# A change to a kernel

A Trainium2 kernel in raw Bass. Each change is traced through the code before it is run; then its result is given, and at the end why.

## The inputs

From the reference program:

~~~python
D_MODEL = 1024
BATCH = 1
SEQ = 512
DEPTH = 1
DEC_BATCH = 8
DEC_SEQ = 16
PAST_LEN = 512
CHUNK = 64
N_MEM = 256
EPS = 1e-6
GDN_HEADS = 4
GDN_DK = 128
GDN_DV = 128
GDN_CONV = 4
GDN_QK = GDN_HEADS * GDN_DK
GDN_V = GDN_HEADS * GDN_DV
GDN_CONV_DIM = 2 * GDN_QK + GDN_V
SC_DIM = 256
SC_GROUPS = 4
SC_CONV = 3
SB_HEADS = 4
SB_DH = 64
SB_W = SB_HEADS * SB_DH
SB_BLOCK = 128
D_MIX = GDN_V + SC_DIM + SB_W
IN_SIZES = (GDN_QK, GDN_QK, GDN_V, GDN_V, GDN_HEADS, GDN_HEADS,
            SC_DIM, SC_DIM, SC_DIM, SB_W, SB_W, SB_W)
D_IN = 2 * GDN_QK + 2 * GDN_V + 2 * GDN_HEADS + 3 * SC_DIM + 3 * SB_W
MEM_HEADS = 4
MEM_DH = 128
MEM_W = MEM_HEADS * MEM_DH
D_FF = 2816
FFN_CONV = 3
kernel_name = "hybrid_streaming_encoder_step"
F32 = jnp.float32
~~~

The reference program's inputs, by name, type and shape:

~~~text
x_prompt: float32 [1, 512, 1024]
x_sample: float32 [8, 16, 1024]
mem_prompt: float32 [1, 256, 1024]
state_gdn: float32 [1, 8, 4, 128, 128]
cache_gdn_conv: float32 [1, 8, 3, 1536]
cache_sc_conv: float32 [1, 8, 2, 256]
cache_sb_k: float32 [1, 8, 512, 4, 64]
cache_sb_v: float32 [1, 8, 512, 4, 64]
cache_mem_k: float32 [1, 8, 256, 4, 128]
cache_mem_v: float32 [1, 8, 256, 4, 128]
cache_ffn_conv: float32 [1, 8, 2, 2816]
norm_mix_g: float32 [1, 1024]
w_in: float32 [1, 1024, 3592]
gdn_conv_w: float32 [1, 4, 1536]
gdn_A_log: float32 [1, 4]
gdn_dt_bias: float32 [1, 4]
gdn_norm_g: float32 [1, 128]
sc_conv_w: float32 [1, 3, 256]
sc_norm_g: float32 [1, 256]
sb_norm_g: float32 [1, 256]
w_mix_out: float32 [1, 1024, 1024]
norm_mem_g: float32 [1, 1024]
mem_in_norm_g: float32 [1, 1024]
w_mq: float32 [1, 1024, 512]
w_mk: float32 [1, 1024, 512]
w_mv: float32 [1, 1024, 512]
mq_norm_g: float32 [1, 128]
mk_norm_g: float32 [1, 128]
w_mo: float32 [1, 512, 1024]
norm_ffn_g: float32 [1, 1024]
w_gate: float32 [1, 1024, 2816]
w_up: float32 [1, 1024, 2816]
ffn_conv_w: float32 [1, 3, 2816]
w_down: float32 [1, 2816, 1024]
~~~

## The kernel

This version passes the check below. Parts that the changes do not touch are left out, as marked.

~~~python
import concourse.bass as bass
from concourse import mybir
from contextlib import ExitStack
import math
F32 = mybir.dt.float32
F32R = mybir.dt.float32r
ALU = mybir.AluOpType
ACT = mybir.ActivationFunctionType
AX = mybir.AxisListType
P = 128
D_MODEL, SEQ, DEC_BATCH, DEC_SEQ, PAST_LEN = 1024, 512, 8, 16, 512
KD = D_MODEL // P
TOK = SEQ + DEC_BATCH * DEC_SEQ
PT = SEQ // P
NT = TOK // P
HALF = TOK // 2
N_MEM, EPS = 256, 1e-6
HEADS, DK = 4, 128
GDN_DIM = 3 * HEADS * DK
SC_DIM, SB_W, SB_DH = 256, 256, 64
# ... lines 21 to 27 left out
RMAX = 14.0
# ... lines 29 to 43 left out
EARLY = 1152
# ... lines 45 to 50 left out
CQ = R3 + 16 * TOK * 4
KT = CQ + 2 * TOK * 4
YB = KT + 2 * TOK * 4
TILE = 2048
# ... lines 55 to 61 left out
def hybrid_step(nc, A, O):
    ctx = ExitStack()
    with ctx:
        at_r5 = [R5]
        def at(name, shape, offset, dt=F32):
            return nc.alloc_sbuf_tensor_at(name, shape, dt, offset=offset)
# ... lines 68 to 76 left out
        def spread(ap, axis, shape):
            return ap.unsqueeze(axis).to_broadcast(shape)
# ... lines 79 to 82 left out
        scr = [at(f"scr{n}", [P, HEADS, P], R0 + 2048 * n) for n in range(10)]
# ... lines 84 to 89 left out
        SLOT = (EARLY, EARLY + 4096, EARLY + 8192, MEMV - 4096, RF, RF + 4096,
# ... lines 91 to 93 left out
        qbl = at("qbl", [P, 2, DEC_BATCH, 32], EARLY + 12288)
        ovs = [at(f"ovs{n}", [P, P], EARLY + 14336 + 512 * n) for n in range(2)]
        XT = [at(f"XT{n}", [P, HEADS, P], EARLY + TILE * n) for n in range(NT)]
        qkD = [at(f"qkD{n}", [P, HEADS, P], EARLY + TILE * (NT + n) if n < 2 else RF + TILE * (n - 2)) for n in range(NT)]
        LT = [at(f"LT{n}", [P, HEADS, P], R5 + TILE * n) for n in range(NT)]
        BT = TILE // 2
        XTb = [at(f"XTb{n}", [P, HEADS, BLOCK], R0 + TILE * (1, 1, 3, 3, 5)[n] + BT * (n % 2)) for n in range(NT)]
        Xb = [at(f"Xb{n}", [P, HEADS, BLOCK], MEMV - 4096 + BT * n if n < PT else R0 + TILE * 5 + BT) for n in range(NT)]
        lmb = [at(f"lmb{n}", [P, HEADS, BLOCK], MEMV + BT * n if n < PT else CQ + BT * (n - PT)) for n in range(LM_RING)]
        stS = at("stS", [P, DEC_BATCH, HEADS, P], R1 + 20480)
        stP = [at(f"stP{n}", [P, HEADS, P], R1 + 20480 + 16384 + 2048 * n) for n in range(2)]
        mkraw = [at(f"mkraw{n}", [P, 2, 512], R1 + 12288 + 4096 * n if n < 7 else EARLY) for n in range(DEC_BATCH)]
        kmT = [at(f"kmT{n}", [P, HEADS, N_MEM], EARLY + 4096 * n if n < 3 else R5 + 3328 + 4096 * (n - 3) if n < 5
                  else R1 + 4096 * (n - 5)) for n in range(DEC_BATCH)]
# ... lines 108 to 121 stand in the diff
        wraw = [at(f"wraw{n}", [P, BLK], R2 + BLK * 4 * n) for n in range(3)]
        wlo = [at(f"wlo{n}", [P, BLK], R2 + BLK * 4 * n, F32R) for n in range(3)]
        whi_gate = at("whi_gate", [P, BLK], EARLY + 4096, F32R)
        whi = [at(f"whi{n}", [P, BLK], R2 + BLK * 4 * (3 + n), F32R) for n in range(2)]
        qkvz = at("qkvz", [P, 16, TOK], R3)
        cq = at("cq", [P, 2, TOK], CQ)
# ... lines 128 to 131 left out
        sqx = [at(f"sqx{n}", [P, 2, TOK], EARLY + 5120 * n) for n in range(3)]
# ... lines 133 to 135 left out
        mrow = [at(f"mrow{n}", [P, D_MODEL], CQ + 4096 * n) for n in range(2)]
# ... lines 137 to 174 left out
        ident = keep("ident", [P, P])
        ones = keep("ones", [P, P])
        uptri = keep("uptri", [P, P])
        up16 = keep("up16", [P, P])
        same16 = keep("same16", [P, P])
# ... lines 180 to 211 left out
        beta = keep("beta", [P, NT, HEADS])
        gdec = keep("gdec", [P, NT, HEADS])
        gtmp = keep("gtmp", [P, 4, NT, HEADS])
        gcs = keep("gcs", [P, NT, 4, HEADS])
        lnr = keep("lnr", [P, NT, HEADS, 2])
        pick = keep("pick", [P, 64])
        ratio = keep("ratio", [P, NT, HEADS])
        gown = keep("gown", [P, HEADS, DEC_BATCH])
        kdec = keep("kdec", [P, NT, HEADS])
        bege = keep("bege", [P, NT, HEADS])
        etot = keep("etot", [P, NT, HEADS])
        etotS = keep("etotS", [P, HEADS, DEC_BATCH])
# ... lines 224 to 230 left out
        bank = [ctx.enter_context(nc.psum_tensor(f"bank{b}", [P, 512], F32)) for b in range(8)]
        bank_full = [sem(f"bank_full{b}") for b in range(8)]
        bank_free = [sem(f"bank_free{b}") for b in range(8)]
        w_loaded = [sem(f"w_loaded{n}") for n in range(3)]
        s = {n: sem(n) for n in (
# ... lines 236 to 242 stand in the diff
            "max_ready", "prob_ready", "om_hi", "qz_ready", "ffn_conv", "ffn_silu", "ahi_ready",
            "alo_ready", "out_sb", "out_mk", "out_mv", "out_rows", "out_frows", "out_pstate", "out_sstate",
            "quarters", "s_raw", "s_hi", "s_lo", *[f"t{n}_{k}" for n in ("raw", "hi", "lo") for k in ("gate", "up")],
            "rows_kept", "rows_back", "tap_ready", "out_y", "dve_chain", "act_chain", "pool_chain")}
        def flat(t):
            return t[:, :, :].rearrange("p a b -> p (a b)")
        def quad(b):
            return bank[b][:, :].rearrange("p (a b) -> p a b", a=4)
# ... lines 251 to 267 left out
        def tri(i):
            return uptri if i < PT else up16
# ... lines 270 to 280 left out
        def filled(eng, key):
            b, n = use[key]
            eng.wait_ge(bank_full[b], n)
            return b
        def evacuated(eng, key):
            b, n = use[key]
            eng.wait_ge(bank_free[b], n)
# ... lines 288 to 311 left out
        def cols(w, c0, n=256):
            blocks.append((w[:, c0:c0 + n].rearrange("(k p) c -> p k c", p=P), KD, n))
            return len(blocks) - 1
        def rows(w, k0, nk, c0):
            blocks.append((w[k0 * P:(k0 + nk) * P, c0:c0 + 512].rearrange("(k p) c -> p k c", p=P), nk, 512))
            return len(blocks) - 1
        B_CK = [rows(A["w_in"], k, 4, CKCOL) for k in (0, 4)]
        B_CQ = cols(A["w_in"], SCOL + 3 * SC_DIM)
        B_SC, B_SX = [cols(A["w_in"], SCOL + SC_DIM * n) for n in (1, 2)]
        B_QKV = [cols(A["w_in"], 256 * n) for n in range(6)]
        B_Z = [cols(A["w_in"], 256 * n) for n in (6, 7)]
        B_SB = cols(A["w_in"], SCOL)
        B_OUT = [[rows(A["w_mix_out"], k, 4, 512 * h) for k in (4, 0)] for h in range(2)]
        B_MK = [rows(A["w_mk"], k, 4, 0) for k in (0, 4)]
        B_MQ = [cols(A["w_mq"], 256 * n) for n in range(2)]
        B_MV = [rows(A["w_mv"], k, 4, 0) for k in (0, 4)]
        B_MO = [[rows(A["w_mo"], 0, 4, 512 * h)] for h in range(2)]
        B_GU = [(cols(A["w_gate"], 256 * n), cols(A["w_up"], 256 * n)) for n in range(FT // 2)]
        B_DN = [[rows(A["w_down"], k, min(4, FT - k), 512 * h) for k in range(0, FT, 4)] for h in range(2)]
# ... lines 331 to 336 stand in the diff
                return whi_gate[:, :].rearrange("p (k c) -> p k c", k=nk)
            return t[i % len(t)][:, 0:nk * n].rearrange("p (k c) -> p k c", k=nk)
        NI = 20
# ... lines 340 to 342 left out
        GN = (4, 5, 6, 7, 0, 1, 2, 3)
        UNITS = [(name, i, c, h) for name, i in [("sC", B_SC), ("sx", B_SX)] + [(("qkv", n), b) for n, b in enumerate(B_QKV)]
                 for c in range(2) for h in range(2)]
        EVENTS = NI + 3
# ... lines 347 to 359 left out
        def _(pe):
            T = nc.tensor
            def take(key, long=False, at=None):
                at = "long" if long else at or ring[0]
                b = rings[at][ring_at[at] % len(rings[at])]
                ring_at[at] += 1
                turns[b] += 1
                use[key] = (b, turns[b])
                if turns[b] > 1:
                    pe.wait_ge(bank_free[b], turns[b] - 1)
                return b
            def done(ins, key):
                ins.then_inc(bank_full[use[key][0]], 1)
            def step(ins, key):
# ... lines 374 to 425 left out
            def fill():
                unit(*next(fills), at="few")
# ... lines 428 to 656 left out
            for u, (name, i, c, h) in enumerate(UNITS):
# ... lines 658 to 675 left out
                    turn_values(back)
                if valued is not None:
                    values(valued)
# ... lines 679 to 694 stand in the diff
                    b = take((name, i))
                    for h in range(HEADS):
# ... lines 697 to 720 stand in the diff
                if n < len(LM_ORDER):
                    l, i = LM_ORDER[n]
                    pe.wait_ge(s["lm_ready"], n + 1)
# ... lines 724 to 1106 left out
        def _(sp):
            D = sp.dma_start
            def load_w(i):
                if i >= 3:
                    passed(sp, i - 3)
                D(wv(wraw, i), blocks[i][0]).then_inc(w_loaded[i % 3], 16)
            D(gains[:, :, :], A["gains"]).then_inc(s["gains_loaded"], 16)
            D(wv(wraw, 0)[:, 0:2, :], blocks[0][0][:, 0:2, :]).then_inc(s["w_first"], 16)
            for p in range(X_PARTS):
                if p == 1:
                    D(wv(wraw, 0)[:, 2:4, :], blocks[0][0][:, 2:4, :]).then_inc(w_loaded[0], 16)
                D(xT[:, 2 * p:2 * p + 2, :], A["xT"][:, 2 * p:2 * p + 2, :]).then_inc(s[f"x_loaded{p}"], 16)
            load_w(1)
            D(lanes[:, :], A["lanes"]).then_inc(s["small_loaded"], 16)
            load_w(2)
            D(mrow[0][:, :], A["mem_prompt"][0:P, :]).then_inc(s["mrow_loaded"], 16)
            D(mrow[1][:, :], A["mem_prompt"][P:2 * P, :]).then_inc(s["mrow_loaded"], 16)
            def load_mem_k(bt):
                D(kmT[bt][:, :, :], A["cache_mem_k"][bt]).then_inc(s[f"k_cache_loaded{bt}"], 16)
            def load_k(bt):
                D(kTs[bt][:, :, :], A["cache_sb_k"][bt]).then_inc(s[f"k_cache_loaded{bt}"], 16)
            def load_v(bt):
                D(vraw[bt][:, :, :], A["cache_sb_v"][bt].rearrange("(j p) c -> p j c", p=P)).then_inc(s[f"v_cache_loaded{bt}"], 16)
            for i in range(3, B_OUT[0][0]):
# ... lines 1131 to 1141 left out
                if i == B_QKV[3]:
                    for x in range(2):
                        filled(sp, ("z", N_S + x, 1))
                        for bt in (4 + 2 * x, 5 + 2 * x):
                            load_k(bt)
                if i == B_QKV[4]:
                    for x in range(2):
                        filled(sp, ("ov", N_S + x))
                        for bt in (4 + 2 * x, 5 + 2 * x):
                            load_v(bt)
                if i == B_QKV[1]:
                    for t in range(NT):
                        evacuated(sp, ("ck", 0, t))
                    for col, name in ((0, "sb_k"), (256, "sb_v")):
                        D(O["p_" + name].rearrange("(t p) c -> p t c", p=P), ckv[:, 0:PT, col:col + 256])\
                            .then_inc(s["out_sb"], 16)
                        D(O["s_" + name], ckv[:, PT, col:col + 256]).then_inc(s["out_sb"], 16)
# ... lines 1159 to 1166 stand in the diff
            load_w(B_OUT[1][0])
            filled(sp, ("o", PT - 1))
            evacuated(sp, ("dS", PT - 1))
            D(xres[:, 0:PT, :], A["x_prompt"].rearrange("(t p) c -> p t c", p=P)).then_inc(s["xres_loaded"], 16)
            D(xres[:, PT, :], A["x_sample"]).then_inc(s["xres_loaded"], 16)
            D(O["p_gdn_state"].rearrange("h k v -> k h v"), stP[(PT - 1) % 2][:, :, :]).then_inc(s["out_pstate"], 16)
            for h in range(HEADS):
                for g in range(2):
                    evacuated(sp, ("dSs", h, g))
            for bt in range(DEC_BATCH):
                D(O["s_gdn_state"][bt].rearrange("h k v -> k h v"), stS[:, bt, :, :]).then_inc(s["out_sstate"], 16)
            D(memT[:, :, :], A["memT"]).then_inc(s["memT_loaded"], 16)
            load_mem_k(2)
            load_w(B_OUT[1][1])
            sp.wait_ge(s["ylo_ready"], 8)
            D(gmem[:, :], A["norm_mem_g"].partition_broadcast(P)).then_inc(s["gm_loaded"], 16)
            D(flanes[:, :], A["flanes"]).then_inc(s["f_loaded"], 16)
            for bt in (3, 4):
                load_mem_k(bt)
            for i in range(B_MK[0], B_MO[0][0] + 1):
                load_w(i)
                if i == B_MQ[1]:
                    D(gffn[:, :], A["norm_ffn_g"].partition_broadcast(P)).then_inc(s["gm_loaded"], 16)
                    for t in range(2):
                        evacuated(sp, ("mk", 0, t))
                    D(O["p_mem_k"].rearrange("(t p) c -> p t c", p=P), mkout[:, :, :]).then_inc(s["out_mk"], 16)
# ... lines 1193 to 1208 left out
            D(O["p_mem_v"].rearrange("(t p) c -> p t c", p=P), memv[:, :, :]).then_inc(s["out_mv"], 16)
# ... lines 1210 to 1212 left out
            for i in range(B_GU[0][1], B_DN[0][0] + 2):
                if i == B_GU[1][1]:
# ... lines 1215 to 1217 left out
                    D(kept, xres[:, :, :]).then_inc(s["rows_kept"], 16)
                load_w(i)
            sp.wait_ge(s["ffn_conv"], FT)
            D(O["ffn_conv"], fcst[:, :, :]).then_inc(s["out_frows"], 16)
            for i in range(B_DN[0][0] + 2, NB):
                load_w(i)
                if i == B_DN[0][0] + 2:
                    passed(sp, ("dn", 0, LEAD - 1))
                    sp.wait_ge(s["rows_kept"], 16)
                    D(xres[:, :, :], kept).then_inc(s["rows_back"], 16)
            for half in range(2):
                for t in range(NT):
# ... lines 1230 to 1232 left out
                    D(dst, xres[:, t, c]).then_inc(s["out_y"], 16)
            for name, n in (("out_sb", 4), ("out_mk", 1), ("out_mv", 1), ("out_rows", 2), ("out_frows", 1),
                            ("out_pstate", 1), ("out_sstate", DEC_BATCH), ("out_y", 2 * NT)):
                sp.wait_ge(s[name], 16 * n)
        @block.gpsimd
        def _(pool):
            G = nc.gpsimd
            chain = [0]
            def link(ins):
                chain[0] += 1
                ins.then_inc(s["pool_chain"], 1)
                pool.wait_ge(s["pool_chain"], chain[0])
# ... lines 1245 to 1247 left out
            G.memset(ones[:, :], 1.0).then_inc(s["ones_ready"], 1)
# ... lines 1249 to 1259 left out
            G.tensor_tensor(add4[:, :], add4[:, :], ident[:, 96:104], ALU.add).then_inc(s["add4_ready"], 1)
# ... lines 1261 to 1302 left out
            for l in range(LEVELS):
                up = lmask[:, l + 1, :] if l < LEVELS - 1 else uptri[:, :]
                link(G.tensor_tensor(lmask[:, l, :], up, lmask[:, l, :], ALU.subtract))
            link(G.tensor_copy(lmask[lower, 0:LEVELS - 1, upper], lmask[lower, 0:LEVELS - 1, lower]))
            link(G.tensor_copy(bident[upper, :], ident[upper, upper]))
            link(G.tensor_copy(bident[lower, :], ident[lower, lower]))
            link(G.tensor_tensor(newi[:, 0:P], same16[:, :], up16[:, :], ALU.subtract))
            for q in range(1, 8):
                link(G.tensor_tensor(newi[:, 0:16], newi[:, 0:16], newi[:, 16 * q:16 * q + 16], ALU.add))
            link(G.tensor_copy(newm[0:64, 96:112], newi[0:64, 0:16]))
            link(G.tensor_copy(newm[64:P, 112:128], newi[64:P, 0:16]))
            G.tensor_scalar(newi[:, :], newm[:, :], -1.0, 1.0, ALU.mult, ALU.add).then_inc(s["consts"], 1)
            past = [n for n in range(NI) if not is_sample(n)]
            for n in past:
                evacuated(pool, ("z", n, 0))
                for t, v in ((att_a, 0.0), (att_m, 1.0)):
                    own = t[n % DEEP][:, 512:640]
                    ins = sel(out=own, in_=own, compare_op=ALU.is_ge, fill=v, base=-1, pattern=[[-1, P]], channel_multiplier=1)
                ins.then_inc(s["past_ready"], 1)
            def decays(i):
# ... lines 1323 to 1359 stand in the diff
                level_mask(n)
                if n == 15:
                    for j in range(NT):
# ... lines 1363 to 1367 left out
            for i in B_OUT[0]:
                cut_lo(i)
            evacuated(pool, ("vn", PT))
            for h in range(HEADS):
                if h >= 2:
                    filled(pool, ("dSs", h - 2, 1))
                G.tensor_tensor(vmask[h % 2][:, :, :], spread(smp_vn[:, h, :], 1, [P, DEC_BATCH, P]),
                                spread(own8[:, :], 2, [P, DEC_BATCH, P]), ALU.mult).then_inc(s["vm_ready"], 1)
# ... lines 1376 to 1391 left out
            def weight_sums(kind, j):
# ... lines 1393 to 1397 left out
                G.tensor_tensor(corner(w, 0, 1), corner(w, 1, 1), corner(w, 0, 1), ALU.subtract).then_inc(s["traw_" + kind], 1)
                pool.wait_ge(s["traw_" + kind], 2 * seventh(kind, j) - 1)
                link(G.tensor_tensor(t[:, 1], corner(w, 1, 1), t[:, 0], ALU.subtract))
                G.tensor_tensor(t[:, 2], corner(w, 1, 0), t[:, 1], ALU.subtract).then_inc(s["traw_" + kind], 1)
# ... lines 1402 to 1406 left out
        def _(act_e):
# ... lines 1408 to 1410 left out
            def link(ins):
                chain[0] += 1
                ins.then_inc(s["act_chain"], 1)
                e.wait_ge(s["act_chain"], chain[0])
# ... lines 1415 to 1427 left out
            def rstd(col, n=1, width=D_MODEL, sem="rstd_ready"):
                link(V(stat[:, 1, col:col + n], stat[:, 0, col:col + n], ACT.Ln, bias=epsc[:, :], scale=1.0 / width))
                V(stat[:, 2, col:col + n], stat[:, 1, col:col + n], ACT.Exp, scale=-0.5).then_inc(s[sem], 1)
# ... lines 1431 to 1438 left out
            def token_hi(p):
                e.wait_ge(s[f"x_loaded{p}"], 16)
                for k in (2 * p, 2 * p + 1):
                    V(xhi[:, k, :], xT[:, k, :], ACT.Copy, scale=gains[:, 0, k:k + 1]).then_inc(s["xhi_ready"], 1)
# ... lines 1443 to 1463 left out
            V(rx[:, :], rx[:, :], ACT.Exp, scale=-0.5).then_inc(s["rx_ready"], 1)
# ... lines 1465 to 1470 left out
            for t in range(NT):
                b = filled(e, ("ck", 0, t))
                V(ckv[:, t, :], bank[b][:, :], ACT.Copy, scale=rcol[:, t:t + 1]).then_inc(bank_free[b], 1)
# ... lines 1474 to 1499 left out
            scale = SB_DH ** -0.5
            def sb_in(n):
# ... lines 1502 to 1509 left out
                for g, (c0, c1) in enumerate(((640 - w, 640),) if kind == "p" else ((0, 512), (512, 640))):
# ... lines 1511 to 1513 left out
                    V(att_m[n % DEEP][:, c0:c1], z, ACT.Sigmoid, scale=-scale).then_inc(bank_free[b], 1)
# ... lines 1515 to 1592 left out
                if u == SUMS_AT:
                    to_sbuf(sumrow, [("l2", h) for h in range(2)])
            cut_hi(B_Z[1])
            z_out(0)
# ... lines 1597 to 1610 stand in the diff
            link(V(gtmp[:, 1], gtmp[:, 3], ACT.Abs))
            link(V(gtmp[:, 1], gtmp[:, 1], ACT.Exp, scale=-1.0))
            V(gtmp[:, 1], gtmp[:, 1], ACT.Ln, bias=ones[:, 0:1])
            V(nA[:, :], alog[:, :], ACT.Exp).then_inc(s["gates_act"], 1)
# ... lines 1615 to 1626 stand in the diff
                for g in range(2):
# ... lines 1628 to 1649 stand in the diff
                if i == 3:
                    cut_hi(B_SB)
            cut_hi(B_OUT[0][0])
            for n, (l, i) in enumerate(LM_ORDER):
# ... lines 1654 to 1667 left out
            for i in range(PT):
                b = filled(e, ("Y", LEVELS - 1, i))
                V(Xb[i][lower, :, :], packed(b)[lower, :, :], ACT.Copy, scale=-1.0).then_inc(bank_free[b], 1)
# ... lines 1671 to 1682 left out
            def vn_part(i):
                b = filled(e, ("vn", i))
                V((smp_vn if i == PT else scr[8 + i % 2])[:, :, :], quad(b), ACT.Copy).then_inc(bank_free[b], 1)
            def o_part(i):
                b = filled(e, ("o", i) if i < PT else ("oT", 0))
                V(qkvz[:, 0:HEADS, i * P:(i + 1) * P], quad(b), ACT.Copy).then_inc(bank_free[b], 1)
            def group_rms(n):
                if n >= 2:
                    e.wait_ge(s["y_ready"], n - 1)
                for h in range(2):
                    b = filled(e, ("gn", n, h))
                    V(rG[n % 2][:, h * HALF:(h + 1) * HALF], bank[b][:, 0:HALF], ACT.Ln, bias=epsc[:, :],
                      scale=1.0 / (DK if GN[n] < 4 else SB_DH)).then_inc(bank_free[b], 1)
                evacuated(e, ("gn", n, 1))
                V(rG[n % 2][:, :], rG[n % 2][:, :], ACT.Exp, scale=-0.5).then_inc(s["rf_ready"], 1)
# ... lines 1698 to 1703 left out
            for i in range(PT):
# ... lines 1705 to 1711 left out
                elif i == 1:
                    b = filled(e, ("o", PT))
                    V(smp_o[:, :, :], quad(b), ACT.Copy).then_inc(bank_free[b], 1)
# ... lines 1715 to 1763 left out
            for t in range(2):
                b = filled(e, ("memkT", t))
                V(memkT[:, :, t * P:(t + 1) * P], quad(b), ACT.Copy).then_inc(bank_free[b], 1)
# ... lines 1767 to 1773 left out
            V(qscale[:, 1], qscale[:, 0], ACT.Exp, scale=-0.5).then_inc(s["qroot_ready"], 1)
# ... lines 1775 to 1792 left out
            def om_part(i):
                b = filled(e, ("om", i))
                V(omhi[:, :, i * P:(i + 1) * P], quad(b), ACT.Copy).then_inc(s["om_hi"], 1)
# ... lines 1796 to 1821 left out
            V(oms[:, :, :], quad(b), ACT.Copy).then_inc(bank_free[b], 1)
# ... lines 1823 to 1841 left out
            def first_tap(ct):
# ... lines 1843 to 1849 left out
                V(out[:, SEQ:TOK].rearrange("p (b t) -> p b t", b=DEC_BATCH), conv_s(t)[:, :, first:first + DEC_SEQ],
                  ACT.Copy, scale=w).then_inc(s["tap_ready"], 1)
# ... lines 1852 to 1905 left out
        def _(dve):
            V = nc.vector
            chain = [0]
            def link(ins):
                chain[0] += 1
                ins.then_inc(s["dve_chain"], 1)
                dve.wait_ge(s["dve_chain"], chain[0])
# ... lines 1913 to 1932 left out
            def hidden_lo(k):
                dve.wait_ge(s["hhi_ready"], k + 1)
                V.tensor_tensor(hlo[:, k, :], xT[:, k, :], hhi[:, k, :].bitcast(F32), ALU.subtract).then_inc(s["hlo_ready"], 1)
            def token_lo(k):
                dve.wait_ge(s["xhi_ready"], k + 1)
                V.scalar_tensor_tensor(out=xlo[:, k, :], in0=xT[:, k, :], scalar=gains[:, 0, k:k + 1],
                                       in1=xhi[:, k, :].bitcast(F32), op0=ALU.mult, op1=ALU.subtract).then_inc(s["xlo_ready"], 1)
# ... lines 1940 to 2050 left out
            def weights(n):
# ... lines 2052 to 2066 left out
                link(V.tensor_tensor_scan(mr, mr, ones[:, 0:1].to_broadcast([P, w]), 1.0, ALU.mult, ALU.mult))
                V.tensor_tensor(a[:, 640 - w:640], a[:, 640 - w:640], m[:, 641 - w:641], ALU.mult)\
                    .then_inc(s["A_ready"], 1)
            def beta_decay():
                dve.wait_ge(s["gates_act"], 2)
                link(V.tensor_scalar(gtmp[:, 0], gtmp[:, 0], 1.0, None, ALU.add))
                V.reciprocal(beta[:, :, :], gtmp[:, 0])
                link(V.tensor_scalar(gtmp[:, 2], gtmp[:, 3], 0.0, None, ALU.max))
                link(V.tensor_tensor(gtmp[:, 2], gtmp[:, 2], gtmp[:, 1], ALU.add))
                link(V.scalar_tensor_tensor(out=gdec[:, :, :], in0=gtmp[:, 2], scalar=-1.0,
                                            in1=spread(nA[:, :], 1, [P, NT, HEADS]), op0=ALU.mult, op1=ALU.mult))
                V.tensor_tensor(gown[:, :, :], spread(gdec[:, PT, :], 2, [P, HEADS, DEC_BATCH]),
                                spread(own8[:, :], 1, [P, HEADS, DEC_BATCH]), ALU.mult).then_inc(s["gates"], 1)
            def log_norms():
                evacuated(dve, ("norms", 0))
# ... lines 2082 to 2090 stand in the diff
                    cut_lo(i + 1)
                if u == 1:
                    b = filled(dve, ("gates", 2))
                    V.tensor_copy(flat(gba), bank[b][:, 0:8 * NT]).then_inc(bank_free[b], 1)
                    evacuated(dve, ("gates", 2))
                    V.tensor_tensor(gtmp[:, 3], gba[:, :, 4:8], spread(dtb[:, :], 1, [P, NT, HEADS]), ALU.add)\
                        .then_inc(s["gates_act"], 1)
# ... lines 2098 to 2101 left out
                if u in EVENT_AT and EVENT_AT[u] < NI:
                    weights(EVENT_AT[u])
                if h == 1 and ct >= 1:
                    silu(ct - 1)
            cut_lo(B_Z[1])
# ... lines 2107 to 2159 stand in the diff
                    cut_lo(B_SB)
                if i >= 1:
                    turn_blocks(i - 1)
            def vk_part(i):
                b = filled(dve, ("Vt", i))
                slots = (smp_v, smp_kb, smp_kd) if i == PT else (scr[i % 2], scr[2 + i % 2], scr[4 + i % 2])
                if 2 <= i < PT:
                    filled(dve, ("dS", i - 2))
                V.tensor_tensor(slots[0][:, :, :], quad(b), spread(beta[:, i, :], 2, [P, HEADS, P]), ALU.mult)\
                    .then_inc(bank_free[b], 1)
                b = filled(dve, ("Kt", i))
                V.tensor_tensor(slots[1][:, :, :], quad(b), spread(bege[:, i, :], 2, [P, HEADS, P]), ALU.mult)\
                    .then_inc(s["kd_ready"], 1)
                V.tensor_tensor(slots[2][:, :, :], quad(b), spread(kdec[:, i, :], 2, [P, HEADS, P]), ALU.mult)\
                    .then_inc(bank_free[b], 1)
            for n, (l, i) in enumerate(LM_ORDER):
# ... lines 2176 to 2182 left out
                if l < last_level(i):
                    V.tensor_tensor(XTb[i][:, :, :], XTb[i][:, :, :], packed(b), ALU.subtract).then_inc(bank_free[b], 1)
# ... lines 2185 to 2226 left out
            for i in range(PT):
                b = filled(dve, ("dS", i))
                if i == 0:
                    V.tensor_copy(stP[0][:, :, :], quad(b)).then_inc(bank_free[b], 1)
# ... lines 2231 to 2257 left out
            def add_res(name, half, t):
                b = filled(dve, (name, half, t))
                c = slice(512 * half, 512 * half + 512)
                V.tensor_tensor(xres[:, t, c], xres[:, t, c], bank[b][:, :], ALU.add).then_inc(bank_free[b], 1)
# ... lines 2262 to 2323 left out
            def om_part(i):
# ... lines 2325 to 2327 left out
                V.tensor_tensor(omlo[:, :, c], quad(b), omhi[:, :, c].bitcast(F32), ALU.subtract).then_inc(bank_free[b], 1)
# ... lines 2329 to 2384 left out
            def act_lo(n):
# ... lines 2386 to 2388 left out
                V.tensor_tensor(lo, act[:, k, :], hi.bitcast(F32), ALU.subtract).then_inc(s["alo_ready"], 1)
            def token_sums():
# ... lines 2391 to 2403 left out
                V.tensor_tensor(raw[3], x(0, 1), raw[1], ALU.subtract).then_inc(s["s_raw"], 4)
# ... lines 2405 to 2409 left out
            def weight_sums(kind, j):
# ... lines 2411 to 2417 left out
                V.tensor_tensor(corner(w, 0, 1), corner(w, 1, 1), corner(w, 0, 1), ALU.subtract).then_inc(s["traw_" + kind], 1)
                dve.wait_ge(s["traw_" + kind], 2 * seventh(kind, j) - 1)
                link(V.tensor_tensor(t[:, 1], corner(w, 1, 1), t[:, 0], ALU.subtract))
                V.tensor_tensor(t[:, 2], corner(w, 1, 0), t[:, 1], ALU.subtract).then_inc(s["traw_" + kind], 1)
# ... lines 2422 to 2561 left out
def _rows(a, first):
# ... lines 2563 to 2565 left out
def kernel(**inputs):
# ... lines 2567 to 2573 left out
    for name, a in given.items():
        arrays[f"in_{name}"] = _np.ascontiguousarray(a)
        A[name] = nc.dram_tensor(f"in_{name}", a.shape, F32, kind="ExternalInput").ap()
# ... lines 2577 to 2586 left out
~~~

## The check

Each version is built for the chip and then run in the instruction-level simulator with its race detector on. The run must end, and the outputs must be finite and agree with the reference within bounds. A version can fail by a data race, a semaphore race, a deadlock, NaN or inf, wrong values, a read of memory that it has not written, or a refusal by the build. The simulator fills memory that was never written with NaN and refuses most reads of bytes that still belong to an earlier tile.

## Change 1, to the kernel above

~~~diff
--- before.py
+++ after.py
@@ -108,14 +108,14 @@
         vmask = [at(f"vmask{n}", [P, DEC_BATCH, P], R5 + 4096 * n) for n in range(2)]
         apart_q, apart_w = [at("apart_q", [P, 2, HEADS, P], R1), at("apart_w", [P, 2, HEADS, P], R1 + 2 * TILE)]
         smp_vn, smp_o = [at(f"smp{n}", [P, HEADS, P], R1 + TILE * (4 + n)) for n in range(2)]
-        rsrc = [[at(f"rsrc{n}{m}", [P, HEADS, P], CQ + TILE * (2 * n + m)) for m in range(2)] for n in range(2)]
+        rowb = [[at(f"rowb{n}{m}", [P, HEADS, P], CQ + TILE * (2 * n + m)) for m in range(2)] for n in range(2)]
+        rowcopy = at("rowcopy", [P, P], EARLY)
         sqG = [at(f"sqG{n}", [P, TOK], CQ + TOK * 4 * n) for n in range(2)]
         rG = [at(f"rG{n}", [P, TOK], KT + TOK * 4 * n) for n in range(2)]
         mxhi = at("mxhi", [P, KD, TOK], R3 + 4 * TOK * 4, F32R)
         mxlo = at("mxlo", [P, KD, TOK], R1, F32R)
         sqA = [at(f"sqA{n}", [P, TOK], EARLY + 2560 * n if n < 4 else RF + 2560 * (n - 4) if n < 7 else SLOT[3]) for n in range(8)]
         sumrow = at("sumrow", [P, TOK], EARLY + 4 * 2560)
-        qdiag = [at(f"qdiag{n}", [P, HEADS, P], EARLY + TILE * n) for n in range(2)]
         gT = at("gT", [P, TOK], YB)
         sqM = [at(f"sqM{n}", [P, TOK], R3 + 30720 + 2560 * n) for n in range(HEADS)]
         qrow = at("qrow", [P, TOK], R3 + 30720 + 2560 * HEADS)
@@ -236,7 +236,7 @@
             "eps_ready", "ident_ready", "consts", "small_loaded", "gains_loaded", "w_first", "w_first_lo", *[f"x_loaded{n}" for n in range(X_PARTS)], "ones_ready", "xhi_ready", "xlo_ready", "sqx_ready", "sqs_ready", "rx_ready",
             "hf_ready", "hhi_ready", "hlo_ready", "mrow_loaded", "memT_loaded", "mem_hi", "mem_lo", "mk_rstd", "pz_ready", "rstd_ready", "xn_ready", "h_hi_ready",
             "w_hi_ready", "w_lo_ready", "w_lo_dve", "w8_ready", "add4_ready", "kstep", "conv_done", "cq_zeros", "sig_ready", "silu_done", "sq_ready",
-            "l2_ready", "ratio_act", "ratio_ready", "decay_row", "decay_src", "beta_src", "gates", "gates_act", "dif_ready", "dt_ready", "dtu_ready", "small_exp",
+            "l2_ready", "ratio_act", "ratio_ready", "gates", "gates_act", "rows_out", *[f"{k}_rows{n}" for k in ("decay", "step") for n in range(2)], "dif_ready", "dt_ready", "dtu_ready", "er_ready", "small_exp",
             "lt_ready", "xt0_ready", "xb_ready", "xt_zero", "lb_ready", "lm_ready", "kd_ready", *[f"v_cache_loaded{n}" for n in range(DEC_BATCH)],
             *[f"k_cache_loaded{n}" for n in range(DEC_BATCH)], "yb_ready", "apart_zero", "apart_ready", "A_ready", "q_blocks", "past_ready", "st_loaded", "vm_ready", "sqf_ready", "rf_ready", "y_ready",
             "yhi_ready", "ylo_ready", "xres_loaded", "gm_loaded", "f_loaded", "qroot_ready", "qscale_ready",
@@ -331,6 +331,11 @@
         NB = len(blocks)
         SEVEN_BLOCKS = {gu_block(kind, j): (kind, j) for kind in SEVEN for j in SEVEN[kind]}
         kept = nc.dram_tensor("kept_rows", (P, NT, D_MODEL), F32).ap()
+        ROWS = 84
+        rows_kept_dram = nc.dram_tensor("token_rows", (ROWS * P,), F32).ap()
+        def token_rows(kind, i):
+            r = 64 + HEADS * i if kind == "step" else HEADS * i if i < PT else 32
+            return rows_kept_dram[r * P:(r + HEADS) * P].partition_broadcast(P)
         def wv(t, i):
             _, nk, n = blocks[i]
             if t is whi and i == B_GU[0][0]:
@@ -679,16 +684,26 @@
                 if scored is not None:
                     scores(scored)
             ring[0] = "gdn"
-            def decay_rows(i):
-                b = take(("gcol", i))
-                T.matmul(bank[b][:, 0:4], (uptri if i < PT else up16)[:, :], gdec[:, i, :], start=True, stop=True)
-                if i == PT:
-                    T.matmul(bank[b][:, 8:8 + HEADS * DEC_BATCH], ones[:, :], flat(gown), start=True, stop=True)
-                done(T.matmul(bank[b][:, 4:8], (ones if i < PT else same16)[:, :], gdec[:, i, :],
-                              start=True, stop=True), ("gcol", i))
-                pe.wait_ge(s["decay_src"], i + 1)
-                b = take(("grow", i))
-                done(T.matmul(bank[b][:, :], ones[:, :], flat(rsrc[i % 2][0]), start=True, stop=True), ("grow", i))
+            def token_columns():
+                b = take(("gcol", 0))
+                o = bank[b]
+                prompt = gdec[:, 0:PT, :].rearrange("p t h -> p (t h)")
+                T.matmul(o[:, 0:16], uptri[:, :], prompt, start=True, stop=True)
+                T.matmul(o[:, 16:20], up16[:, :], gdec[:, PT, :], start=True, stop=True)
+                T.matmul(o[:, 20:36], ones[:, :], prompt, start=True, stop=True)
+                T.matmul(o[:, 36:40], same16[:, :], gdec[:, PT, :], start=True, stop=True)
+                done(T.matmul(o[:, 40:40 + HEADS * DEC_BATCH], ones[:, :], flat(gown), start=True, stop=True), ("gcol", 0))
+            def rows_of_tokens():
+                pe.wait_ge(s["l2_ready"], 1)
+                b = take(("rows", 0))
+                o = bank[b]
+                query = lnr[:, :, :, :].rearrange("p t h e -> p (t h) e")[:, :, 0]
+                T.matmul(o[0:16, 0:P], gdec[:, 0:PT, :].rearrange("p t h -> p (t h)"), uptri[:, :], start=True, stop=False)
+                T.matmul(o[0:16, 0:P], query[:, 0:16], ident[:, :], start=False, stop=True)
+                T.matmul(o[32:36, 0:P], gdec[:, PT, :], up16[:, :], start=True, stop=False)
+                T.matmul(o[32:36, 0:P], query[:, 16:20], ident[:, :], start=False, stop=True)
+                pe.wait_ge(s["ratio_ready"], 1)
+                done(T.matmul(o[64:84, 0:P], flat(ratio), ident[:, :], start=True, stop=True), ("rows", 0))
             def key_products(i):
                 tt = slice(i * P, (i + 1) * P)
                 for name, f0 in (("kk", 4), ("qk", 0)):
@@ -697,24 +712,16 @@
                         ins = T.matmul(bank[b][:, h * P:(h + 1) * P], qkvz[:, 4 + h, tt], qkvz[:, f0 + h, tt],
                                        start=True, stop=True)
                     done(ins, (name, i))
-            def beta_rows(i):
-                pe.wait_ge(s["beta_src"], i + 1)
-                b = take(("brow", i))
-                done(T.matmul(bank[b][:, :], ones[:, :], flat(rsrc[i % 2][1]), start=True, stop=True), ("brow", i))
-            for n in range(4):
+            for n in range(3):
                 fill()
             pe.wait_ge(s["gates"], 1)
-            decay_rows(0)
+            rows_of_tokens()
+            token_columns()
+            fill()
             for i in range(NT):
                 if i > 0:
                     fill()
-                else:
-                    key_products(0)
-                if i + 1 < NT:
-                    decay_rows(i + 1)
-                if i > 0:
-                    key_products(i)
-                beta_rows(i)
+                key_products(i)
             pe.wait_ge(s["silu_done"], 12)
             def level_products(n):
                 y = dx = None
@@ -1159,8 +1166,24 @@
             sp.wait_ge(s["conv_done"], 14)
             D(O["gdn_conv"], cst[:, :, :]).then_inc(s["out_rows"], 16)
             D(O["sc_conv"], scst[:, :, :]).then_inc(s["out_rows"], 16)
-            for i in B_OUT[0]:
-                load_w(i)
+            def load_rows(i):
+                if i >= 2:
+                    sp.wait_ge(s["er_ready"], i - 1)
+                    sp.wait_ge(s["dif_ready"], i - 1)
+                D(flat(rowb[i % 2][0]), token_rows("decay", i)).then_inc(s[f"decay_rows{i % 2}"], 16)
+                if i >= 2:
+                    sp.wait_ge(s["dtu_ready"], i - 1)
+                D(flat(rowb[i % 2][1]), token_rows("step", i)).then_inc(s[f"step_rows{i % 2}"], 16)
+            evacuated(sp, ("rows", 0))
+            D(rows_kept_dram.rearrange("(r c) -> r c", c=P), rowcopy[0:ROWS, :]).then_inc(s["rows_out"], 16)
+            sp.wait_ge(s["rows_out"], 16)
+            filled(sp, ("z", NI - 1, 0))
+            load_rows(0)
+            load_rows(1)
+            load_w(B_OUT[0][0])
+            for i in range(2, NT):
+                load_rows(i)
+            load_w(B_OUT[0][1])
             passed(sp, B_SB)
             for bt in range(DEC_BATCH):
                 D(stS[:, bt, :, :], A["state_gdn"][bt].rearrange("h k v -> k h v")).then_inc(s["st_loaded"], 16)
@@ -1323,37 +1346,29 @@
                 pool.wait_ge(s["dt_ready"], i + 1)
                 if i >= 2:
                     pool.wait_ge(s["lt_ready"], i - 1)
-                G.tensor_tensor(scr[8 + i % 2][:, :, :], scr[4 + i % 2][:, :, :],
-                                spread(tri(i)[:, :], 1, [P, HEADS, P]), ALU.mult).then_inc(s["dtu_ready"], 1)
+                link(G.tensor_tensor(scr[8 + i % 2][:, :, :], scr[4 + i % 2][:, :, :],
+                                     spread(tri(i)[:, :], 1, [P, HEADS, P]), ALU.mult))
+                pool.wait_ge(s[f"step_rows{i % 2}"], 16 * (i // 2 + 1))
+                G.tensor_tensor(scr[2 * (i % 2)][:, :, :], scr[8 + i % 2][:, :, :], rowb[i % 2][1][:, :, :],
+                                ALU.mult).then_inc(s["dtu_ready"], 1)
             def level_mask(n):
                 l, i = LM_ORDER[n]
                 if n >= LM_RING:
                     filled(pool, ("Y",) + LM_ORDER[n - LM_RING])
                 G.tensor_tensor(lmb[n % LM_RING][:, :, :], LTb[i][:, :, :], spread(lmask[:, l, upper], 1, [P, HEADS, BLOCK]),
                                 ALU.mult).then_inc(s["lm_ready"], 1)
-            def beta_source(i):
-                if i >= 2:
-                    filled(pool, ("brow", i - 2))
-                G.tensor_tensor(rsrc[i % 2][1][:, :, :], spread(ident[:, :], 1, [P, HEADS, P]),
-                                spread(ratio[:, i, :], 2, [P, HEADS, P]), ALU.mult).then_inc(s["beta_src"], 1)
-            pool.wait_ge(s["ratio_ready"], 1)
-            filled(pool, ("z", NI - 1, 0))
-            beta_source(0)
-            beta_source(1)
             decays(0)
             for i in range(NT):
                 if i + 1 < NT:
                     decays(i + 1)
                 else:
-                    filled(pool, ("brow", PT))
+                    pool.wait_ge(s["er_ready"], NT)
                     for n in range(PT, PT + 2):
                         level_mask(n)
                 pool.wait_ge(s["lb_ready"], i + 1)
                 link(G.tensor_tensor(XTb[i][:, :, :], LTb[i][:, :, :], spread(lmask[:, 0, upper], 1, [P, HEADS, BLOCK]), ALU.mult))
                 G.tensor_tensor(XTb[i][:, :, :], spread(bident[:, :], 1, [P, HEADS, BLOCK]), XTb[i][:, :, :], ALU.subtract)\
                     .then_inc(s["xt0_ready"], 1)
-                if i + 2 < NT:
-                    beta_source(i + 2)
                 if i < PT:
                     level_mask(i)
             for n in range(PT + 2, len(LM_ORDER)):
@@ -1597,14 +1612,6 @@
             gate(11)
             to_yc(1)
             e.preload_act_table_set(LN_EXP)
-            def decay_source(i):
-                if i >= 2:
-                    filled(e, ("grow", i - 2))
-                for h in range(HEADS):
-                    V(rsrc[i % 2][0][:, h, :], tri(i)[:, :], ACT.Copy, scale=gdec[:, i, h:h + 1])
-                for h in range(HEADS):
-                    ins = V(qdiag[i % 2][:, h, :], ident[:, :], ACT.Copy, scale=lnr[:, i, h, 0:1])
-                ins.then_inc(s["decay_row"], 1)
             evacuated(e, ("gates", 2))
             e.wait_ge(s["gates_act"], 1)
             V(gtmp[:, 0], gba[:, :, 0:4], ACT.Exp, scale=-1.0)
@@ -1615,12 +1622,18 @@
             b = filled(e, ("norms", 0))
             V(lnr[:, :, :, :].rearrange("p t h e -> p (t h e)"), bank[b][:, 0:8 * NT], ACT.Ln, bias=epsc[:, :]).then_inc(bank_free[b], 1)
             z_out(1)
-            e.wait_ge(s["gates"], 1)
-            filled(e, ("z", NI - 1, 0))
             e.wait_ge(s["l2_ready"], 1)
-            decay_source(0)
             V(ratio[:, :, :], ratio[:, :, :], ACT.Exp, scale=-0.5).then_inc(s["ratio_act"], 1)
-            decay_source(1)
+            b = filled(e, ("rows", 0))
+            for r in (slice(0, 16), slice(32, 36), slice(64, ROWS)):
+                ins = V(rowcopy[r, :], bank[b][r, 0:P], ACT.Copy)
+            ins.then_inc(bank_free[b], 1)
+            evacuated(e, ("rows", 0))
+            evacuated(e, ("gcol", 0))
+            V(kdec[:, :, :], gcs[:, :, 2, :], ACT.Exp)
+            V(bege[:, :, :], gcs[:, :, 3, :], ACT.Exp)
+            V(etot[:, 0:PT, :], gcs[:, 0:PT, 1, :], ACT.Exp)
+            V(etotS[:, :, :], etotS[:, :, :], ACT.Exp).then_inc(s["small_exp"], 1)
             z_out(2)
             def blocks_out(i):
                 e.wait_ge(s["lt_ready"], i + 1)
@@ -1628,22 +1641,11 @@
                     ins = V(LTb[i][half64(g), :, :], LT[i][half64(g), :, half64(g)], ACT.Copy)
                 ins.then_inc(s["lb_ready"], 1)
             for i in range(NT):
-                evacuated(e, ("gcol", i))
-                V(kdec[:, i, :], gcs[:, i, 2, :], ACT.Exp)
-                V(bege[:, i, :], gcs[:, i, 3, :], ACT.Exp)
-                if i < PT:
-                    ins = V(etot[:, i, :], gcs[:, i, 1, :], ACT.Exp)
-                else:
-                    ins = V(etotS[:, :, :], etotS[:, :, :], ACT.Exp)
-                ins.then_inc(s["small_exp"], 1)
                 e.wait_ge(s["dif_ready"], i + 1)
                 V(scr[4 + i % 2][:, :, :], scr[4 + i % 2][:, :, :], ACT.Exp).then_inc(s["dt_ready"], 1)
                 if i >= 2:
                     e.wait_ge(s["lt_ready"], i - 1)
-                b = filled(e, ("grow", i))
-                V(scr[6 + i % 2][:, :, :], quad(b), ACT.Exp).then_inc(bank_free[b], 1)
-                if i + 2 < NT:
-                    decay_source(i + 2)
+                V(scr[6 + i % 2][:, :, :], rowb[i % 2][0][:, :, :], ACT.Exp).then_inc(s["er_ready"], 1)
                 z_out(3 + i)
                 if i >= 1:
                     blocks_out(i - 1)
@@ -2082,9 +2084,6 @@
                 link(V.tensor_tensor(ratio[:, :, :], lnr[:, :, :, 1], lnr[:, :, :, 0], ALU.subtract))
                 V.tensor_scalar(lnr[:, :, :, 0], lnr[:, :, :, 0], -0.5, -0.5 * math.log(DK), ALU.mult, ALU.add)
                 V.tensor_scalar(lnr[:, :, :, 1], lnr[:, :, :, 1], -0.5, None, ALU.mult).then_inc(s["l2_ready"], 1)
-            def query_norm(i):
-                dve.wait_ge(s["decay_row"], i + 1)
-                V.tensor_tensor(rsrc[i % 2][0][:, :, :], rsrc[i % 2][0][:, :, :], qdiag[i % 2][:, :, :], ALU.add)                    .then_inc(s["decay_src"], 1)
             for u, (name, i, c, h) in enumerate(UNITS):
                 ct = (u - 8) // 2
                 if c == 0 and h == 0:
@@ -2107,53 +2106,48 @@
             silu(11)
             beta_decay()
             log_norms()
-            query_norm(0)
             dve.wait_ge(s["ratio_act"], 1)
             V.scalar_tensor_tensor(out=ratio[:, :, :], in0=ratio[:, :, :], scalar=DK ** 0.5, in1=beta[:, :, :],
                                    op0=ALU.mult, op1=ALU.mult).then_inc(s["ratio_ready"], 1)
-            query_norm(1)
             dve.wait_ge(s["out_sb"], 64)
             passed(dve, ("av", NI - 1))
+            def token_columns():
+                b = filled(dve, ("gcol", 0))
+                cols = bank[b][:, 0:4 * NT].rearrange("p (t h) -> p t h", h=HEADS)
+                ends_ = bank[b][:, 4 * NT:8 * NT].rearrange("p (t h) -> p t h", h=HEADS)
+                link(V.tensor_tensor(gcs[:, :, 0, :], cols, lnr[:, :, :, 1], ALU.subtract))
+                V.tensor_tensor(gcs[:, :, 3, :], cols, lnr[:, :, :, 1], ALU.add)
+                V.tensor_tensor(gcs[:, :, 2, :], ends_, gcs[:, :, 0, :], ALU.subtract)
+                V.tensor_copy(gcs[:, 0:PT, 1, :], ends_[:, 0:PT, :])
+                V.tensor_copy(flat(etotS), bank[b][:, 8 * NT:8 * NT + HEADS * DEC_BATCH]).then_inc(bank_free[b], 1)
             def decay_part(i):
-                b = filled(dve, ("gcol", i))
-                link(V.tensor_tensor(gcs[:, i, 0, :], bank[b][:, 0:4], lnr[:, i, :, 1], ALU.subtract))
-                V.tensor_tensor(gcs[:, i, 3, :], bank[b][:, 0:4], lnr[:, i, :, 1], ALU.add)
-                V.tensor_tensor(gcs[:, i, 2, :], bank[b][:, 4:8], gcs[:, i, 0, :], ALU.subtract)
-                if i < PT:
-                    ins = V.tensor_copy(gcs[:, i, 1, :], bank[b][:, 4:8])
-                else:
-                    ins = V.tensor_copy(flat(etotS), bank[b][:, 8:8 + HEADS * DEC_BATCH])
-                ins.then_inc(bank_free[b], 1)
-                b = filled(dve, ("grow", i))
+                dve.wait_ge(s[f"decay_rows{i % 2}"], 16 * (i // 2 + 1))
                 if i >= 2:
                     dve.wait_ge(s["dtu_ready"], i - 1)
                 for h in range(HEADS):
-                    ins = V.tensor_scalar(scr[4 + i % 2][:, h, :], bank[b][:, h * P:(h + 1) * P], gcs[:, i, 0, h:h + 1], RMAX,
+                    ins = V.tensor_scalar(scr[4 + i % 2][:, h, :], rowb[i % 2][0][:, h, :], gcs[:, i, 0, h:h + 1], RMAX,
                                           ALU.subtract, ALU.min)
                 ins.then_inc(s["dif_ready"], 1)
             def turn_blocks(i, first=True):
                 if first:
                     dve.wait_ge(s["xt0_ready"], i + 1)
                 V.transpose(flat(Xb[i]), flat(XTb[i])).then_inc(s["xb_ready"], 1)
+            token_columns()
             decay_part(0)
             for i in range(NT):
                 tt = slice(i * P, (i + 1) * P)
                 if i + 1 < NT:
                     decay_part(i + 1)
-                dve.wait_ge(s["small_exp"], i + 1)
-                V.tensor_tensor(bege[:, i, :], bege[:, i, :], beta[:, i, :], ALU.mult)
+                if i == 0:
+                    dve.wait_ge(s["small_exp"], 1)
+                    V.tensor_tensor(bege[:, :, :], bege[:, :, :], beta[:, :, :], ALU.mult)
                 dve.wait_ge(s["dtu_ready"], i + 1)
                 d = scr[8 + i % 2][:, :, :]
                 b = filled(dve, ("qk", i))
                 V.tensor_tensor(qkD[i][:, :, :], quad(b), d, ALU.mult).then_inc(bank_free[b], 1)
                 b = filled(dve, ("kk", i))
-                V.tensor_tensor(LT[i][:, :, :], quad(b), d, ALU.mult).then_inc(bank_free[b], 1)
-                if i + 2 < NT:
-                    query_norm(i + 2)
-                evacuated(dve, ("kk", i))
-                b = filled(dve, ("brow", i))
-                V.tensor_tensor(LT[i][:, :, :], LT[i][:, :, :], quad(b), ALU.mult).then_inc(bank_free[b], 1)
-                evacuated(dve, ("grow", i))
+                V.tensor_tensor(LT[i][:, :, :], quad(b), scr[2 * (i % 2)][:, :, :], ALU.mult).then_inc(bank_free[b], 1)
+                dve.wait_ge(s["er_ready"], i + 1)
                 er = scr[6 + i % 2]
                 V.tensor_tensor(qkvz[:, 0:HEADS, tt], qkvz[:, 0:HEADS, tt], er[:, :, :], ALU.mult).then_inc(s["lt_ready"], 1)
                 if i == 3:
~~~

### Trace

**1. The hunks in order.**
- `rsrc` becomes `rowb` (same bytes at `CQ`). `rowcopy` [128,128] is added at `EARLY`, and `qdiag` is removed.
- Semaphores `decay_row`, `decay_src`, `beta_src` go. `rows_out`, `decay_rows0/1`, `step_rows0/1`, `er_ready` come.
- DRAM tensor `token_rows` of 84×128 floats, with broadcast reader `token_rows(kind, i)`.
- PE: `token_columns` (bank key `("gcol", 0)`) and `rows_of_tokens` (key `("rows", 0)`) replace `decay_rows`.
- PE: `beta_rows` goes, and the fills are regrouped.
- SP: store of `rowcopy[0:ROWS, :]`, then `load_rows(0..4)` into `rowb`.
- Pool: `decays` also writes `scr[2 * (i % 2)]`, and `beta_source` goes.
- ACT: `decay_source` goes; three copies into `rowcopy`; the small exps run once; the loop reads `rowb`.
- DVE: `query_norm` goes, `token_columns` comes, and `decay_part` reads `rowb`.

**2. Counts and shapes.** NT = 5, PT = 4. Fills before: 4 + 4 = 8. Fills after: 3 + 1 + 4 = 8. The `gcol` columns 0:16, 16:20, 20:36, 36:40, 40:72 match the DVE's `0:4 * NT`, `4 * NT:8 * NT` and `8 * NT:8 * NT + 32`. Each matmul there is its own group on its own columns. `token_rows` reads rows 0:4, 4:8, 8:12, 12:16 and 32:36 for decay, and rows 64:68 up to 80:84 for step. These agree with the matmul outputs.

**3. PSUM groups in `("rows", 0)`.** The outputs start at partitions 0, 32 and 64, three different quadrants. The Trainium skill, "PSUM — Partial Sum Buffer", states that a first matmul clears written-bits per bank and quadrant. Each `start=True` therefore leaves the other groups alone. The page warns about different row tiles in one bank; all five matmuls contract over 128 partitions from partition 0. The ACT copies start at partitions 0, 32 and 64 as well. No group is damaged.

**4. Who writes `rowcopy` before its first read?** The only printed writer is `for r in (slice(0, 16), slice(32, 36), slice(64, ROWS))`, which covers 16 + 4 + 20 = 40 partitions. The reader is `D(rows_kept_dram.rearrange(...), rowcopy[0:ROWS, :])`, which covers 84 partitions. Partitions 16:32 and 36:64, 44 in all, 512 bytes each, are never written under the name `rowcopy`. The bytes `EARLY` to `EARLY + 512` also lie under `sqx[0]`, `sqA[0]` and `SLOT[0]`, so those partitions hold what an earlier tensor left. The gap rows in DRAM are never loaded back (step 2), so no output depends on them. The DMA itself still reads 44 partitions that belong to an earlier tensor or were never written. The simulator refuses most reads of bytes still owned by an earlier tile, and this read happens on every schedule.

**5. Is the ACT write into `rowcopy` ordered after the earlier users of `EARLY`?** The old ACT write to `qdiag[0]` at `EARLY` stood behind `filled(e, ("z", NI - 1, 0))`, which is removed. The new write stands behind `filled(e, ("rows", 0))`. The PE issues that group after the whole `UNITS` loop and its `scores` calls. The PSUM page states that matmuls start and complete in program order, so the increment on the last `rows` matmul covers the last `z` matmul, and also the `norms` and `l2` matmuls. The removed wait is implied by the new one. Which other engines read `sqA[0]` and the slots is in lines left out.

**6. Is the DMA read of `rowcopy` ordered before the next writer of `EARLY`?** That writer is `XT[0]`, whose writing lines are left out. A chain exists: `rows_out` ≥ 16, then `load_rows`, then `decay_rows`, `dif_ready`, `dtu_ready`, `lt_ready`, `lb_ready`. Anything behind `lt_ready` comes after the store has finished. On the other side, `evacuated(sp, ("rows", 0))` waits on the increment attached to the third ACT copy, on a queue the same page gives as strict FIFO.

**7. ACT reads `rowb[i % 2][0]`: is it ordered after the load?** ACT has no wait on `decay_rows`. It waits `dif_ready` ≥ i + 1, raised by the DVE after `dve.wait_ge(s[f"decay_rows{i % 2}"], 16 * (i // 2 + 1))`. For i = 0, 2, 4 that is 16, 32, 48 on `decay_rows0`; for i = 1, 3 it is 16, 32 on `decay_rows1`. The chain through the DVE orders the read.

**8. Reloading `rowb`.** For i = 2 the SP waits `er_ready` ≥ 1, `dif_ready` ≥ 1 and `dtu_ready` ≥ 1; for i = 4 it waits for 3 on each. These are the ACT, DVE and Pool readers of trip i − 2. Each slot semaphore has one DMA in flight, since load i is issued only after the readers of load i − 2 passed their wait. The first loads stand behind `filled(sp, ("z", NI - 1, 0))`, the wait the old writers of these bytes had. No two increments can meet one wait.

**9. `lmb[4]`, `lmb[5]` at `CQ` overlap `rowb[0][0]`.** The last load there is i = 4, and its readers are DVE `decay_part(4)` and ACT trip 4. The Pool waits `er_ready` ≥ 5, and that ACT instruction follows `e.wait_ge(s["dif_ready"], 5)`. Both readers are done before `level_mask(4)`.

**10. `scr[0]` and `scr[2]`, newly written by the Pool.** The reader is DVE `LT[i] = quad(b) * scr[2 * (i % 2)]` behind `dtu_ready` ≥ i + 1. The rewrite at i ≥ 2 waits `lt_ready` ≥ i − 1, raised by a later DVE instruction of trip i − 2. `scr[2]` sits at `R0 + 4096`, while `XTb` uses tiles 1, 3 and 5 of `R0`, so they do not overlap. The first write follows `dt_ready`, which follows `dif_ready`, which follows `dve.wait_ge(s["out_sb"], 64)` and `passed(dve, ("av", NI - 1))`. `vk_part` rewrites these tiles later on the DVE itself. All Pool operands are in SBUF.

**11. Can the waits form a cycle?** PE waits `gates`, `l2_ready`, `ratio_ready`. The DVE raises `l2_ready`, then waits `ratio_act`, which ACT raises after `z_out(1)` and `l2_ready`. `z_out(0)` and `z_out(1)` depend on fills issued before `rows_of_tokens`, if three fills suffice; that body is left out. ACT then waits `rows` full and `gcol` free. The DVE reaches `token_columns` without needing `z_out(2)`. `load_w(B_OUT[0][0])` waits `passed(sp, B_Z[0])`, and `load_w(B_OUT[0][1])` now follows `load_rows(4)`. `cut_hi(B_OUT[0][0])` comes after the ACT loop. Whether the bank ring has room for `rows`, `gcol` and the key products is in lines left out. The printed lines show no cycle.

**12. Values.** Row (t, h) at column j is the sum over p of `gdec[p]·tri(t)[p, j]` plus `lnr[j, ..., 0]`, which is what the ones-matmul over `rsrc + qdiag` gave. `LT` remains kk · d · ratio row, with the products regrouped. `ratio` is read by the PE behind `ratio_ready`, and `lnr` behind `l2_ready`. The arithmetic is unchanged up to rounding.

**13. Weighing.** The orderings in steps 5 to 10 close on printed waits, apart from users of `EARLY` in unseen lines. A race there or a cycle over banks is possible but not shown. The read in step 4 is certain on every schedule and comes before any `rowb` load. The forecast is a refusal of the store `rowcopy[0:ROWS, :]`, which reads partitions 16:32 and 36:64 that `rowcopy` never wrote.

Verdict before the run: it reads memory that it has not written, or goes out of bounds (chance of passing: 14 in 100).

### Result

The version read memory that it had not written, or went out of bounds.

~~~text
RuntimeError: Attempt to read data for sbuf tensor rowcopy_159 (id: 116) accessed memory that's potentially conflicting with
  - sqA0_166 (line 67, 
~~~

## Trying a fix

Step 4 found this: the refused read of `rowcopy` is the 84-partition store, and `sqA0` is the earlier tensor it named at `EARLY`. The message is cut after `line 67`. The repair must store only the 16, 4 and 20 written partitions; `token_rows` loads no others.

~~~diff
--- before.py
+++ after.py
@@ -1176,6 +1176,7 @@
                 D(flat(rowb[i % 2][1]), token_rows("step", i)).then_inc(s[f"step_rows{i % 2}"], 16)
             evacuated(sp, ("rows", 0))
-            D(rows_kept_dram.rearrange("(r c) -> r c", c=P), rowcopy[0:ROWS, :]).then_inc(s["rows_out"], 16)
-            sp.wait_ge(s["rows_out"], 16)
+            for r in (slice(0, 16), slice(32, 36), slice(64, ROWS)):
+                D(rows_kept_dram.rearrange("(r c) -> r c", c=P)[r, :], rowcopy[r, :]).then_inc(s["rows_out"], 16)
+            sp.wait_ge(s["rows_out"], 48)
             filled(sp, ("z", NI - 1, 0))
             load_rows(0)
~~~

Each store now reads exactly the partitions that one ACT copy wrote, so no byte of `sqA0` is touched. Three increments of 16 make 48, and the wait counts all of them before any load. The gap rows in DRAM stay unwritten and unread. The remaining risk is a fault that the early stop hid: a bank-ring cycle or another user of `EARLY` in left-out lines. The printed waits show neither, so a pass is likely. Chance of passing: 80 in 100.

The patched version passed the check.

The run confirms that the three stores, counted to 48, end the refusal and that no second fault shows in the simulator; the patched version was not run on a chip. It cures the fault: the gap read is gone, and the change is kept for two more DMAs. In the forecast, "no byte of `sqA0` is touched" holds only of bytes that still belong to `sqA0`: on the 40 partitions the stores read addresses under it that the ACT copies had overwritten. The forecast's "must" is too strict: by the same rule, filling all of `rowcopy` before the ACT copies would also leave the single store no unwritten partition to read; that was not run.

## Why change 1 failed

The rule is the simulator's, as the check gives it: most reads of bytes that still belong to an earlier tile are refused, whether or not an output uses them. Before the change the gap did not exist: the printed writers of `rsrc` and `qdiag` filled all 128 partitions of each. By the code, a chip would only carry the stale rows into unused rows of `token_rows`.

The trace in hindsight. The forecast was right, and step 4 decided it by setting the writer's partitions against the reader's. It left open whether the gap held an earlier tensor's data or was never written; the message shows the former.

Steps 5, 6 and 11 rested partly on left-out lines: other users of `EARLY`, the fill bodies and the bank ring. The patched version keeps those orderings, apart from a store split in three, and passes with the race detector on, so in the simulator those doubts close. The outputs agree within bounds, which bears out step 12. The trace forecast no second fault, and none appeared.

To carry over. When a new SBUF tensor is written in separate partition ranges, list the partitions its writers cover and compare them with the range of every reader. A reader that spans the gaps reads an earlier tensor's bytes or memory never written, even if no output uses them.
